# Order of the expert weight loads on the sync queue: gate/up slots of the next expert ahead of the current expert's down slots

A Trainium2 kernel in raw Bass, reviewed for correctness before it was run.

## The reference

~~~python
import math
import jax, jax.numpy as jnp
from jax import lax
import numpy as np
D_MODEL = 1024
BATCH = 1
SEQ = 1024
DEPTH = 1
DA_HEADS = 4
DA_HALF = 64
DA_VDIM = 2 * DA_HALF
DA_WIDTH = DA_HEADS * DA_VDIM
ROPE_THETA = 500000.0
ROPE_DIM = DA_HALF // 4
QBLK = 128
RET_HEADS = 4
RET_KDIM = 128
RET_VDIM = 128
RET_WIDTH = RET_HEADS * RET_VDIM
RET_THETA = 10000.0
RCHUNK = 128
SPLIT_SIZES = [DA_WIDTH, DA_WIDTH, DA_WIDTH,
               RET_HEADS * RET_KDIM, RET_HEADS * RET_KDIM, RET_WIDTH, RET_WIDTH,
               D_MODEL, D_MODEL]
IN_COLS = sum(SPLIT_SIZES)
N_GROUPS = 4
EXPERTS_PER_GROUP = 8
N_EXPERTS = N_GROUPS * EXPERTS_PER_GROUP
TOP_K = 2
EXPERT_FF = 512
MOE_BLOCK = 128
EPS = 1e-6
kernel_name = "hybrid_diffattn_retention_hiermoe"
def rms_norm(x, g):
    xf = x.astype(jnp.float32)
    y = xf * lax.rsqrt(jnp.mean(xf * xf, axis=-1, keepdims=True) + EPS)
    return (y * g.astype(jnp.float32)).astype(x.dtype)
def apply_rope(x, positions, rot_dim, theta):
    half = rot_dim // 2
    freqs = jnp.power(jnp.float32(theta), -2.0 * jnp.arange(half, dtype=jnp.float32) / rot_dim)
    ang = positions.astype(jnp.float32)[..., None] * freqs
    ang = ang.reshape(ang.shape[:2] + (1,) * (x.ndim - 3) + (half,))
    cos, sin = jnp.cos(ang), jnp.sin(ang)
    xf = x.astype(jnp.float32)
    x1, x2, rest = xf[..., :half], xf[..., half:rot_dim], xf[..., rot_dim:]
    out = jnp.concatenate([x1 * cos - x2 * sin, x2 * cos + x1 * sin, rest], axis=-1)
    return out.astype(x.dtype)
def diff_attention(q, k, v, lam):
    B, S, H, _, d = q.shape
    nb = S // QBLK
    scale = 1.0 / math.sqrt(d)
    qb = q.reshape(B, nb, QBLK, H, 2, d).transpose(1, 0, 2, 3, 4, 5)
    kpos = jnp.arange(S)
    def one_block(args):
        qblk, i = args
        s = jnp.einsum('bqhcd,bkhcd->bhcqk', qblk, k).astype(jnp.float32) * scale
        qpos = i * QBLK + jnp.arange(QBLK)
        mask = kpos[None, :] <= qpos[:, None]
        p = jax.nn.softmax(jnp.where(mask, s, -jnp.inf), axis=-1)
        a = p[:, :, 0] - lam * p[:, :, 1]
        return jnp.einsum('bhqk,bkhe->bqhe', a.astype(v.dtype), v)
    o = lax.map(one_block, (qb, jnp.arange(nb)))
    return o.transpose(1, 0, 2, 3, 4).reshape(B, S, H, v.shape[-1])
def retention(q, k, v):
    B, S, H, dk = q.shape
    dv = v.shape[-1]
    C = RCHUNK
    nc = S // C
    log_g = jnp.log1p(-jnp.exp2(-5.0 - jnp.arange(H, dtype=jnp.float32)))
    idx = jnp.arange(C, dtype=jnp.float32)
    rel = idx[:, None] - idx[None, :]
    dmask = jnp.where(rel[None] >= 0, jnp.exp(jnp.maximum(rel, 0.0)[None] * log_g[:, None, None]), 0.0)
    zeta = jnp.exp((C - 1 - idx)[None, :] * log_g[:, None])
    xi = jnp.exp((idx + 1.0)[None, :] * log_g[:, None])
    g_chunk = jnp.exp(C * log_g)
    qc = q.reshape(B, nc, C, H, dk)
    kc = k.reshape(B, nc, C, H, dk)
    vc = v.reshape(B, nc, C, H, dv)
    s = jnp.einsum('bnihd,bnjhd->bnhij', qc, kc) * dmask
    o_intra = jnp.einsum('bnhij,bnjhe->bnihe', s, vc)
    kv = jnp.einsum('bnjhd,hj,bnjhe->nbhde', kc, zeta, vc)
    def step(r, kv_n):
        return g_chunk[None, :, None, None] * r + kv_n, r
    _, r_prev = lax.scan(step, jnp.zeros((B, H, dk, dv), jnp.float32), kv)
    o_cross = jnp.einsum('bnihd,hi,nbhde->bnihe', qc, xi, r_prev)
    return (o_intra + o_cross).reshape(B, S, H, dv)
def hier_moe(h, w_gr, b_gr, w_er, b_er, w_gate, w_up, w_down):
    B, S, D = h.shape
    N = B * S
    hf = h.reshape(N, D)
    gl = (hf @ w_gr + b_gr).astype(jnp.float32)
    g_idx = jnp.argmax(gl, axis=-1)
    p_g = jnp.take_along_axis(jax.nn.softmax(gl, axis=-1), g_idx[:, None], axis=1)[:, 0]
    el = (hf @ w_er + b_er).astype(jnp.float32).reshape(N, N_GROUPS, EXPERTS_PER_GROUP)
    el_sel = jnp.take_along_axis(el, g_idx[:, None, None], axis=1)[:, 0]
    top_v, top_i = lax.top_k(el_sel, TOP_K)
    w = jax.nn.softmax(top_v, axis=-1) * p_g[:, None]
    e_flat = (g_idx[:, None] * EXPERTS_PER_GROUP + top_i).reshape(-1).astype(jnp.int32)
    w_flat = w.reshape(-1)
    NK = N * TOP_K
    order = jnp.argsort(e_flat)
    e_s = e_flat[order]
    t_s = (order // TOP_K).astype(jnp.int32)
    w_s = w_flat[order]
    counts = jnp.zeros((N_EXPERTS,), jnp.int32).at[e_flat].add(1)
    padded = ((counts + MOE_BLOCK - 1) // MOE_BLOCK) * MOE_BLOCK
    pad_end = jnp.cumsum(padded)
    pad_start = pad_end - padded
    start = jnp.cumsum(counts) - counts
    dest = pad_start[e_s] + jnp.arange(NK, dtype=jnp.int32) - start[e_s]
    P = NK + N_EXPERTS * MOE_BLOCK
    nblk = P // MOE_BLOCK
    row_tok = jnp.zeros((P,), jnp.int32).at[dest].set(t_s)
    row_w = jnp.zeros((P,), jnp.float32).at[dest].set(w_s)
    blk_expert = jnp.clip(jnp.searchsorted(pad_end, jnp.arange(nblk, dtype=jnp.int32) * MOE_BLOCK, side='right'),
                          0, N_EXPERTS - 1)
    xs = hf[row_tok].reshape(nblk, MOE_BLOCK, D)
    def expert_block(args):
        xb, eid = args
        a = xb @ w_gate[eid]
        u = xb @ w_up[eid]
        return (jax.nn.silu(a) * u) @ w_down[eid]
    ys = lax.map(expert_block, (xs, blk_expert)).reshape(P, D)
    out = jnp.zeros((N, D), h.dtype).at[row_tok].add(ys * row_w[:, None].astype(h.dtype))
    return out.reshape(B, S, D)
def setup_inputs(seed: int = 0) -> dict:
    key = jax.random.key(seed)
    ks = jax.random.split(key, 24)
    nrm = lambda k, shape, fan: jax.random.normal(k, shape, jnp.float32) * fan ** -0.5
    gain = lambda k, shape: 1.0 + 0.02 * jax.random.normal(k, shape, jnp.float32)
    L = DEPTH
    x = jax.random.normal(ks[0], (BATCH, SEQ, D_MODEL), jnp.float32)
    offsets = jax.random.randint(ks[1], (BATCH, 1), 0, 1024, jnp.int32)
    positions = (offsets + jnp.arange(SEQ, dtype=jnp.int32)[None, :]).astype(jnp.int32)
    return {
        "x": x,
        "positions": positions,
        "norm1_g": gain(ks[2], (L, D_MODEL)),
        "w_in": nrm(ks[3], (L, D_MODEL, IN_COLS), D_MODEL),
        "q_norm_g": gain(ks[4], (L, DA_HALF)),
        "k_norm_g": gain(ks[5], (L, DA_HALF)),
        "lambda_q1": 0.1 * jax.random.normal(ks[6], (L, DA_HALF), jnp.float32),
        "lambda_k1": 0.1 * jax.random.normal(ks[7], (L, DA_HALF), jnp.float32),
        "lambda_q2": 0.1 * jax.random.normal(ks[8], (L, DA_HALF), jnp.float32),
        "lambda_k2": 0.1 * jax.random.normal(ks[9], (L, DA_HALF), jnp.float32),
        "diff_subln_g": gain(ks[10], (L, DA_VDIM)),
        "ret_gn_g": gain(ks[11], (L, RET_WIDTH)),
        "ret_gn_b": 0.02 * jax.random.normal(ks[12], (L, RET_WIDTH), jnp.float32),
        "w_branch_a": nrm(ks[13], (L, DA_WIDTH, D_MODEL), DA_WIDTH),
        "w_branch_b": nrm(ks[14], (L, RET_WIDTH, D_MODEL), RET_WIDTH),
        "w_out": nrm(ks[15], (L, D_MODEL, D_MODEL), D_MODEL),
        "norm2_g": gain(ks[16], (L, D_MODEL)),
        "w_group_router": nrm(ks[17], (L, D_MODEL, N_GROUPS), D_MODEL),
        "b_group_router": 0.01 * jax.random.normal(ks[18], (L, N_GROUPS), jnp.float32),
        "w_expert_router": nrm(ks[19], (L, D_MODEL, N_EXPERTS), D_MODEL),
        "b_expert_router": 0.01 * jax.random.normal(ks[20], (L, N_EXPERTS), jnp.float32),
        "w_gate": nrm(ks[21], (L, N_EXPERTS, D_MODEL, EXPERT_FF), D_MODEL),
        "w_up": nrm(ks[22], (L, N_EXPERTS, D_MODEL, EXPERT_FF), D_MODEL),
        "w_down": nrm(ks[23], (L, N_EXPERTS, EXPERT_FF, D_MODEL), EXPERT_FF),
    }
def reference(x, positions, norm1_g, w_in, q_norm_g, k_norm_g, lambda_q1, lambda_k1, lambda_q2, lambda_k2,
              diff_subln_g, ret_gn_g, ret_gn_b, w_branch_a, w_branch_b, w_out, norm2_g,
              w_group_router, b_group_router, w_expert_router, b_expert_router, w_gate, w_up, w_down):
    B, S, D = x.shape
    split_idx = np.cumsum(SPLIT_SIZES)[:-1].tolist()
    for l in range(DEPTH):
        lam_init = 0.8 - 0.6 * math.exp(-0.3 * l)
        h = rms_norm(x, norm1_g[l])
        qa, ka, va, qb, kb, vb, gb, gate_a, gate_b = jnp.split(h @ w_in[l], split_idx, axis=-1)
        qa = apply_rope(rms_norm(qa.reshape(B, S, DA_HEADS, 2, DA_HALF), q_norm_g[l]), positions, ROPE_DIM, ROPE_THETA)
        ka = apply_rope(rms_norm(ka.reshape(B, S, DA_HEADS, 2, DA_HALF), k_norm_g[l]), positions, ROPE_DIM, ROPE_THETA)
        va = va.reshape(B, S, DA_HEADS, DA_VDIM)
        lam = (jnp.exp(jnp.sum(lambda_q1[l].astype(jnp.float32) * lambda_k1[l].astype(jnp.float32)))
               - jnp.exp(jnp.sum(lambda_q2[l].astype(jnp.float32) * lambda_k2[l].astype(jnp.float32)))
               + lam_init)
        oa = rms_norm(diff_attention(qa, ka, va, lam), diff_subln_g[l]) * (1.0 - lam_init)
        ya = oa.reshape(B, S, DA_WIDTH) @ w_branch_a[l]
        qr = apply_rope(qb.reshape(B, S, RET_HEADS, RET_KDIM), positions, RET_KDIM, RET_THETA).astype(jnp.float32)
        kr = apply_rope(kb.reshape(B, S, RET_HEADS, RET_KDIM), positions, RET_KDIM, RET_THETA).astype(jnp.float32) * RET_KDIM ** -0.5
        vr = vb.reshape(B, S, RET_HEADS, RET_VDIM).astype(jnp.float32)
        ob = retention(qr, kr, vr)
        mu = jnp.mean(ob, axis=-1, keepdims=True)
        var = jnp.mean(jnp.square(ob - mu), axis=-1, keepdims=True)
        ob = ((ob - mu) * lax.rsqrt(var + EPS)).reshape(B, S, RET_WIDTH)
        ob = (ob * ret_gn_g[l].astype(jnp.float32) + ret_gn_b[l].astype(jnp.float32)).astype(x.dtype)
        yb = (jax.nn.silu(gb) * ob) @ w_branch_b[l]
        merged = jax.nn.sigmoid(gate_a) * ya + jax.nn.sigmoid(gate_b) * yb
        x = x + merged @ w_out[l]
        h2 = rms_norm(x, norm2_g[l])
        x = x + hier_moe(h2, w_group_router[l], b_group_router[l], w_expert_router[l], b_expert_router[l],
                         w_gate[l], w_up[l], w_down[l])
    return x
_drawn_inputs = setup_inputs
def setup_inputs(seed=0):
    import zlib
    import numpy as np
    out = dict(_drawn_inputs(seed))
    spreads = {}
    factors = {'q_norm_g': 3.25,
     'k_norm_g': 2.864,
     'lambda_q1': 2.716,
     'lambda_k2': 7.36,
     'diff_subln_g': 9.941,
     'ret_gn_g': 15.885,
     'ret_gn_b': 15.703,
     'b_group_router': 12.827,
     'b_expert_router': 14.238,
     'norm2_g': 4.525}
    for name, (base, spread) in spreads.items():
        noise = np.random.default_rng([zlib.crc32(name.encode()), seed]).standard_normal(out[name].shape)
        drawn = base * np.exp(spread * noise) if base else spread * noise
        out[name] = __import__('jax').numpy.asarray(drawn.astype(out[name].dtype))
    for name, factor in factors.items():
        out[name] = (out[name] * factor).astype(out[name].dtype)
    return out
~~~

## The kernel before

This version passed the check below.

Parts that the change does not touch are left out, as marked.

~~~python
from contextlib import ExitStack
import math
import numpy as np
import concourse.bass as bass
from concourse import mybir
ALU = mybir.AluOpType
ACT = mybir.ActivationFunctionType
AX_X = mybir.AxisListType.X
F32 = mybir.dt.float32
F32R = mybir.dt.float32r
I32 = mybir.dt.int32
DS = bass.ds
P = 128
EPS = 1e-6
BIG_NEG = -1.0e30
QA, KA, VA, QB, KB, VB, GB, GATE_A, GATE_B = 0, 512, 1024, 1536, 2048, 2560, 3072, 3584, 4608
N_TILES = 8
N_KD = 8
N_HEADS = 4
N_EXP = 32
N_GRP = 4
EPG = 8
FF = 512
LAM_INIT = 0.8 - 0.6 * math.exp(-0.3 * 0)
BLOCK = 128
MAX_BLOCKS = 8
FREE = 1
DMA = 16
CONST_WIDTHS = [
# ... lines 30 to 33 left out
CONST_AT = {}
# ... lines 35 to 38 left out
N_CONST = _at
def constants():
# ... lines 41 to 47 left out
    c["iota"] = np.tile(np.arange(256.0), (P, 1))
    fa = np.power(np.float32(500000.0), (-2.0 * np.arange(8, dtype=np.float32) / np.float32(16)).astype(np.float32))
    fr = np.power(np.float32(10000.0), (-2.0 * np.arange(64, dtype=np.float32) / np.float32(128)).astype(np.float32))
    c["freq"] = np.tile(np.concatenate([fa, fr]), (P, 1))
# ... lines 52 to 54 left out
    c["ret_g"] = np.tile(gamma ** P, (P, 1))
    c["ret_ginv"] = np.tile(gamma ** -P, (P, 1))
# ... lines 57 to 59 left out
    c["iota_grp"] = np.tile(np.arange(4.0), (P, 1))
    c["iota_exp8"] = np.tile(np.arange(8.0), (P, 1))
# ... lines 62 to 67 left out
def decoder_layer(nc, T):
    with ExitStack() as ctx:
# ... lines 70 to 79 left out
        def psum(name, shape):
            return ctx.enter_context(nc.psum_tensor(name, shape, F32))
        def sem(name):
            return ctx.enter_context(nc.semaphore(name))
        KIB = 1024
# ... lines 85 to 101 left out
        R_HT, R_A, R_B, R_OT = place(64 * KIB), place(24 * KIB), place(32 * KIB), place(32 * KIB)
        R_WORK = cursor[0]
# ... lines 104 to 122 left out
        KH = sb("KH", [P, 1024], F32R)
        KL = sb("KL", [P, 1024], F32R)
        QH = sb("QH", [P, 128], F32R)
        QL = sb("QL", [P, 128], F32R)
        V = sb("V", [P, N_TILES, 128])
# ... lines 128 to 147 left out
        U = sb("U", [P, 2, 128])
# ... lines 149 to 192 left out
        goh = rq("goh", [P, 8, 4])
        elsel = rq("elsel", [P, 4, 8, 8])
        esum = rq("esum", [P, 2, 8, 8])
        el8 = rq("el8", [P, 8, 8])
        vtop = rq("vtop", [P, 2, 8])
        epen = rq("epen", [P, 8, 8])
        eidx = rq("eidx", [P, 2, 8])
        eoh = rq("eoh", [P, 8, 8])
        el8b = rq("el8b", [P, 8, 8])
        vdiff = rq("vdiff", [P, 8])
        vexp = rq("vexp", [P, 8])
        vden = rq("vden", [P, 8])
        eglob = rq("eglob", [P, 2, 8])
        oh = rq("oh", [P, 2, 8, 32])
        mask = rq("mask", [P, 8, 32])
        before = rq("before", [P, 9, 32])
        posm = rq("posm", [P, 2, 8, 32])
        pos = rq("pos", [P, 2, 8])
        pos_i = rq("pos_i", [P, 2, 8], I32)
        slot_i = rq("slot_i", [P, 2, 8], I32)
        blk_i = rq("blk_i", [P, 2, 8], I32)
        slotf = rq("slotf", [P, 2, 8])
        blkf = rq("blkf", [P, 2, 8])
        key = rq("key", [P, 2, 8])
        pick = [rq(f"pick{i}", [P, 128]) for i in range(2)]
        keyid = [rq(f"keyid{i}", [P, 256]) for i in range(2)]
        padded = rq("padded", [P, 256])
        zf = rq("zf", [P, 256])
        ids_scatter = rt("ids_scatter", [P, 256], I32)
        ids_gather = rt("ids_gather", [P, 256], I32)
        counts_f = rq("counts_f", [P, 33])
        counts_i = rt("counts_i", [P, 33], I32)
        cur_gather = rt("cur_gather", [P, 1], I32)
        cur_scatter = rt("cur_scatter", [P, 1], I32)
        slot_at = [R_B, R_B + 16 * KIB, R_HT, R_HT + 16 * KIB, R_OT, R_OT + 16 * KIB]
        w_in6 = [sb(f"w_slot{i}", [P, 2048], F32, at=slot_at[i]) for i in range(6)]
        w_low = [sb(f"w_low{i}", [P, 2048], F32R, at=slot_at[i]) for i in range(6)]
        w_high = [sb(f"w_high{i}", [P, 2048], F32R, at=slot_at[i] + 8 * KIB) for i in range(6)]
        e_at = [max(R_WORK, 0)]
        def ex(name, shape, dt=F32):
            at = e_at[0]
            e_at[0] = at + int(np.prod(shape[1:])) * 4
            assert e_at[0] <= R_WORK + 36 * KIB
            return nc.alloc_sbuf_tensor_at(name, shape, dt, offset=at)
        xe = sb("xe", [P, 1024], F32, at=R_A)
        xeH = sb("xeH", [P, 8, 128], F32R, at=R_A + 4 * KIB)
        xeL = sb("xeL", [P, 8, 128], F32R, at=R_A + 8 * KIB)
        silu = sb("silu", [P, 512], F32, at=R_A + 12 * KIB)
        hid = sb("hid", [P, 512], F32, at=R_A + 14 * KIB)
        hidH = sb("hidH", [P, 4, 128], F32R, at=R_A + 16 * KIB)
        hidL = sb("hidL", [P, 4, 128], F32R, at=R_A + 18 * KIB)
        y = sb("y", [P, 1024], F32, at=R_A + 20 * KIB)
        comb = sb("comb", [P, 2, 2, 1024], F32, at=R_WORK + 8 * KIB)
        res = sb("res", [P, 2, 1024], F32, at=R_WORK + 24 * KIB)
        PROJ = [psum("proj0", [P, 512]), psum("proj1", [P, 512])]
        SC = psum("scores", [P, 2, 1024])
        TB = psum("turned", [P, 512])
        OB = psum("outs", [P, 512])
        h2_dram = nc.dram_tensor("h2_rows", (1024, 1024), F32, kind="Internal").ap()
        y_dram = nc.dram_tensor("y_rows", (2048, 1024), F32, kind="Internal").ap()
        w_in_v = T["w_in"][0].rearrange("(k p) c -> p k c", p=P)
        wa_v = T["w_branch_a"][0].rearrange("(k p) c -> p k c", p=P)
        wb_v = T["w_branch_b"][0].rearrange("(k p) c -> p k c", p=P)
        wo_v = T["w_out"][0].rearrange("(k p) c -> p k c", p=P)
        x_v = T["x"][0].rearrange("(i p) d -> p i d", p=P)
        out_v = T["out"][0].rearrange("(i p) d -> p i d", p=P)
        h2_v = h2_dram.rearrange("(i p) d -> p i d", p=P)
        y_v = y_dram.rearrange("(c i p) d -> p c i d", c=2, p=P)
        wg_v = T["w_gate"][0].rearrange("e (p k) f -> e p (k f)", p=P)
        wu_v = T["w_up"][0].rearrange("e (p k) f -> e p (k f)", p=P)
        wd_v = T["w_down"][0].rearrange("e (p k) n -> e p (k n)", p=P)
        def bank(n):
            if n < 4:
                return SC[:, n // 2, (n % 2) * 512:(n % 2) * 512 + 512]
            return [PROJ[0], PROJ[1], TB, OB][n - 4][:, :]
        names = """rows_stored consts_in small_in x_in0 x_in1 x_in2 x_in3 x_sq_done x_ms_done x_rstd_done xn_done xT_done hH_done
            hL_done lam_step lam_expd ang_step angle_done trig_done wA_landed wA_high wA_low
            wB_landed wB_high wB_low gn_landed t_free projA projB sqA_done vA_done ssA_done msA_done
            rstdA_done normA_done ropeA_step ropedA qkTA qkHA scored masked maxed negged exped
            rowsum_inv p1_scaled probs_done aT1 aT2 pv_done o_sq o_ms o_rstd oN_done oTA qkS_done
            vg_done eg_done cosB sinB ropedB eg1 egr sg_done qkTB kv_done U_done st_done sT_done oB
            bn_s bn_a bn_v bn_r onR_done gate_step gated gTB wC_landed0 wC_landed1 wC_high wC_low
            gates_done ys_done sig_exp sig_one sig_inv sig_mul merged_step wD_landed0 wD_landed1
            wD_high wD_low x2_in mH mL d_done x2_done g2_in router_in n2_sq n2_ms n2_rstd h2_done
            h2T_done h2T_out lg_done logit_done h2_stored0 h2_stored1 rstep ract pmm pick_done
            pick_used ids_done w_land0 w_land1 w_land2 w_land3 w_land4 w_land5 w_free_gu w_free_d
            idx_copied xe_landed xeT_done xeH_done xeL_done silu_done hid_done hidT_done hidH_done
            hidL_done y_out scattered comb_in0 comb_in1 comb_mid res_done out_stored0 out_stored1
            head_consts gu_high gu_low d_high d_low xe_zero v_w v_hi v_lo""".split()
        S = {n: sem(n) for n in names}
        block = ctx.enter_context(nc.Block())
        N_STEPS = 2 * N_TILES + 3
        PREP = {2: [0], 3: [1], 4: [2, 3], 5: [4], 6: [5], 7: [6, 7]}
        def tile_at(s):
            return ("A", s) if 0 <= s < N_TILES else ("B", s - N_TILES) if N_TILES <= s < 2 * N_TILES else (None, 0)
        def overflow(eng, block_of):
            most = eng.value_load(counts_i[0:1, 32:33], min_val=0, max_val=1024)
            with eng.If(most > BLOCK):
                n = eng.alloc_register()
                eng.reg_mov(n, 0)
                with eng.Fori(1, MAX_BLOCKS) as b:
                    with eng.Fori(0, N_EXP) as e:
                        held = eng.value_load(counts_i[0:1, DS(e, 1)], min_val=0, max_val=1024)
                        with eng.If(held > b * BLOCK):
                            block_of(eng.snap(n), e, b)
                            eng.reg_add(n, n, 1)
                        with eng.Else():
                            eng.nop()
                        eng.nop()
                eng.nop()
            with eng.Else():
                eng.nop()
            eng.nop()
        STARTS_FREE = """t_free ssA_done ropedB sg_done qkTA ropedA gated gTB U_done sT_done
            exped eg_done onR_done pv_done projB qkS_done sig_mul y_out""".split()
        @block.sync
        def _(sp):
            for name in STARTS_FREE:
                sp.sem_inc(S[name], FREE)
            sp.dma_start(x_all[:, 0:2, :], x_v[:, 0:2, :]).then_inc(S["x_in0"], DMA)
            sp.dma_start(consts[:], T["consts"]).then_inc(S["consts_in"], DMA)
            sp.dma_start(g1_cols, T["norm1_g"][0].rearrange("(k p) -> p k", p=P),
                         allow_slow_non_contiguous=True).then_inc(S["small_in"], DMA)
            for j in range(1, 4):
                sp.dma_start(x_all[:, 2 * j:2 * j + 2, :], x_v[:, 2 * j:2 * j + 2, :]).then_inc(S[f"x_in{j}"], DMA)
            sp.dma_start(subln_col, T["diff_subln_g"][0].rearrange("(p o) -> p o", o=1),
                         allow_slow_non_contiguous=True).then_inc(S["small_in"], DMA)
            sp.dma_start(posi[:], T["positions"][0].rearrange("(i p) -> p i", p=P),
                         allow_slow_non_contiguous=True).then_inc(S["small_in"], DMA)
            for j, n in enumerate(("lambda_q1", "lambda_k1", "lambda_q2", "lambda_k2")):
                sp.dma_start(lam_rows[:, j, :], T[n][0].partition_broadcast(P)).then_inc(S["small_in"], DMA)
            for j, n in enumerate(("q_norm_g", "k_norm_g")):
                sp.dma_start(gains[:, j, :], T[n][0].partition_broadcast(P)).then_inc(S["small_in"], DMA)
            def load_A(head):
                for j, col in enumerate((QA, KA, VA)):
                    sp.dma_start(wA_in[:, :, 128 * j:128 * j + 128],
                                 w_in_v[:, :, DS(head * 128 + col, 128)]).then_inc(S["wA_landed"], DMA)
            load_A(0)
            sp.wait_ge(S["xT_done"], 16)
            with sp.Fori(0, N_HEADS) as h:
                h8 = sp.snap(h * 8)
                sp.wait_ge(S["projB"], h8 + FREE)
                sp.wait_ge(S["gated"], h8 + FREE)
                for j, col in enumerate((QB, KB, VB, GB)):
                    sp.dma_start(wB_in[:, :, 128 * j:128 * j + 128],
                                 w_in_v[:, :, DS(h * 128 + col, 128)]).then_inc(S["wB_landed"], DMA)
                for j, n in enumerate(("ret_gn_g", "ret_gn_b")):
                    sp.dma_start(gn_rows[:, j, :],
                                 T[n][0][DS(h * 128, 128)].partition_broadcast(P)).then_inc(S["gn_landed"], DMA)
                sp.wait_ge(S["projA"], h8 + 8)
                load_A(h + 1)
            def load_C(m, slot):
                sp.dma_start(wC_in[slot][:, 0:8, :], w_in_v[:, :, DS(m * 128 + GATE_A, 128)]).then_inc(S[f"wC_landed{slot}"], DMA)
                sp.dma_start(wC_in[slot][:, 8:16, :], w_in_v[:, :, DS(m * 128 + GATE_B, 128)]).then_inc(S[f"wC_landed{slot}"], DMA)
                sp.dma_start(wC_in[slot][:, 16:20, :], wa_v[:, :, DS(m * 128, 128)]).then_inc(S[f"wC_landed{slot}"], DMA)
                sp.dma_start(wC_in[slot][:, 20:24, :], wb_v[:, :, DS(m * 128, 128)]).then_inc(S[f"wC_landed{slot}"], DMA)
            sp.wait_ge(S["projB"], 8 * N_HEADS + FREE)
            load_C(0, 0)
            sp.wait_ge(S["wA_low"], 8 * N_HEADS + 8)
            load_C(1, 1)
            with sp.Fori(1, 4) as j:
                sp.wait_ge(S["ys_done"], j * 4 - 2)
                load_C(j * 2, 0)
                sp.wait_ge(S["ys_done"], j * 4)
                load_C(j * 2 + 1, 1)
            sp.wait_ge(S["ys_done"], 14)
            sp.dma_start(wD_in[0][:], wo_v[:, :, 0:512]).then_inc(S["wD_landed0"], DMA)
            sp.wait_ge(S["ys_done"], 16)
            sp.dma_start(wD_in[1][:], wo_v[:, :, 512:1024]).then_inc(S["wD_landed1"], DMA)
            sp.dma_start(x2[:], x_v).then_inc(S["x2_in"], DMA)
            sp.dma_start(g2_row[:], T["norm2_g"][0].partition_broadcast(P)).then_inc(S["g2_in"], DMA)
            sp.dma_start(wr[:, :, 0:4], T["w_group_router"][0].rearrange("(k p) c -> p k c", p=P)).then_inc(S["router_in"], DMA)
            sp.dma_start(wr[:, :, 4:36], T["w_expert_router"][0].rearrange("(k p) c -> p k c", p=P)).then_inc(S["router_in"], DMA)
            sp.dma_start(br[:, 0:4], T["b_group_router"][0].partition_broadcast(P)).then_inc(S["router_in"], DMA)
            sp.dma_start(br[:, 4:36], T["b_expert_router"][0].partition_broadcast(P)).then_inc(S["router_in"], DMA)
            def load_gu(e, slots=range(4), land="w_land"):
                for c in slots:
                    v = (wg_v, wu_v)[c % 2]
                    sp.dma_start(w_in6[c][:], v[e][:, (c // 2) * 2048:(c // 2) * 2048 + 2048]).then_inc(S[f"w_land{c}"], DMA)
            def load_d(e, slots=(4, 5)):
                for c in slots:
                    sp.dma_start(w_in6[c][:], wd_v[e][:, (c - 4) * 2048:(c - 4) * 2048 + 2048]).then_inc(S[f"w_land{c}"], DMA)
            sp.wait_ge(S["d_done"], 8)
            load_gu(0, (0, 1))
            for i in range(N_TILES):
                sp.wait_ge(S["h2_done"], i + 1)
                sp.dma_start(h2_v[:, i, :], h2[:, i % 2, :]).then_inc(S[f"h2_stored{i % 2}"], DMA)
            sp.wait_ge(S["d_done"], 16)
            load_gu(0, (2, 3))
            load_d(0)
            with sp.Fori(1, N_EXP) as e:
                for c in range(4):
                    sp.wait_ge(S["w_free_gu"], e * 4 + (c - 3))
                    load_gu(e, (c,))
                for c in (4, 5):
                    sp.wait_ge(S["w_free_d"], e * 2 + (c - 5))
                    load_d(e, (c,))
            sp.wait_ge(S["ids_done"], 1)
            def loads_again(n, e, b):
                sp.wait_ge(S["scattered"], n * DMA + DMA * N_EXP)
                for c in range(4):
                    sp.dma_start(w_in6[c][:], (wg_v, wu_v)[c % 2][e][:, (c // 2) * 2048:(c // 2) * 2048 + 2048]).then_inc(S["v_w"], DMA)
                for c in (4, 5):
                    sp.dma_start(w_in6[c][:], wd_v[e][:, (c - 4) * 2048:(c - 4) * 2048 + 2048]).then_inc(S["v_w"], DMA)
            overflow(sp, loads_again)
            sp.wait_ge(S["rows_stored"], 1)
            for i in range(N_TILES):
                if i >= 2:
                    sp.wait_ge(S["res_done"], i - 1)
                for c in range(2):
                    sp.dma_start(comb[:, i % 2, c, :], y_v[:, c, i, :]).then_inc(S[f"comb_in{i % 2}"], DMA)
            sp.wait_ge(S["out_stored0"], DMA * N_TILES // 2)
            sp.wait_ge(S["out_stored1"], DMA * N_TILES // 2)
        def turn_rows(pe, src_rows, dst, step, n):
            for k in range(n):
                last = pe.transpose(dst[:, k * 128:(k + 1) * 128], src_rows[:, DS(k, 128, step=step)], ident)
            return last
        def gate_up(pe, c):
            for k in range(4):
                kk = (c // 2) * 4 + k
                last = split3(pe, PROJ[c % 2][:, :], (xeH[:, kk, :], xeL[:, kk, :]),
                              (w_high[c][:, k * 512:(k + 1) * 512], w_low[c][:, k * 512:(k + 1) * 512]),
                              kk == 0, kk == 7)
            return last
        def down(pe, c):
            for k in range(2):
                kk = (c - 4) * 2 + k
                for half in range(2):
                    lo = k * 1024 + half * 512
                    last = split3(pe, SC[:, 1, half * 512:(half + 1) * 512], (hidH[:, kk, :], hidL[:, kk, :]),
                                  (w_high[c][:, lo:lo + 512], w_low[c][:, lo:lo + 512]), kk == 0, kk == 3)
            return last
        T_PER_HEAD = 28 + 16
        @block.tensor
        def _(pe):
            pe.wait_ge(S["consts_in"], DMA)
            for n in range(16):
                half, k = n // 8, n % 8
                pe.wait_ge(S["xn_done"], 4 * half + 4)
                if n >= 4:
                    pe.wait_ge(S["hL_done"], n - 3)
                for i in range(4):
                    last = pe.transpose(bank(n % 4)[:, i * 128:(i + 1) * 128],
                                        x_all[:, 4 * half + i, k * 128:(k + 1) * 128], ident)
                last.then_inc(S["xT_done"], 1)
            pe.wait_ge(S["hL_done"], 16)
            with pe.Fori(0, N_HEADS) as h:
                h8, h7, hT_ = pe.snap(h * 8), pe.snap(h * 7), pe.snap(h * T_PER_HEAD)
                t_used = [0]
                def take_turned():
                    pe.wait_ge(S["t_free"], hT_ + t_used[0] + FREE)
                    t_used[0] += 1
                def project(s, ks):
                    unit, i = tile_at(s)
                    if ks[0] == 0:
                        if s == 0:
                            pe.wait_ge(S["wA_low"], h8 + 8)
                        if s == N_TILES:
                            pe.wait_ge(S["wB_low"], h8 + 8)
                        before_unit, before_i = tile_at(s - 2)
                        if before_unit == "A":
                            pe.wait_ge(S["normA_done"], h8 + (before_i + 1))
                        elif before_unit == "B":
                            pe.wait_ge(S["eg_done"], h8 + (before_i + 1) + FREE)
                        else:
                            pe.wait_ge(S["eg_done"], h8 + FREE)
                    wh, wl, cols = (wAH, wAL, 384) if unit == "A" else (wBH, wBL, 512)
                    for k in ks:
                        last = split3(pe, PROJ[s % 2][:, 0:cols],
                                      (hTH[:, k, i * 128:(i + 1) * 128], hTL[:, k, i * 128:(i + 1) * 128]),
                                      (wh[:, k, :], wl[:, k, :]), k == 0, k == 7)
                    if ks[-1] == 7:
                        last.then_inc(S["projA" if unit == "A" else "projB"], 1)
                for s in range(N_STEPS):
                    projecting = s < 2 * N_TILES
                    (u1, i1), (u2, i2), (u3, i3) = tile_at(s - 1), tile_at(s - 2), tile_at(s - 3)
                    if u3 == "A":
                        pe.wait_ge(S["oN_done"], h8 + (i3 + 1))
                        take_turned()
                        pe.transpose(TB[:, 0:128], oN[:, :], ident).then_inc(S["oTA"], 1)
                    if u3 == "B":
                        pe.wait_ge(S["gated"], h8 + (i3 + 1) + FREE)
                        take_turned()
                        pe.transpose(TB[:, 0:128], gatedR[:, :], ident).then_inc(S["gTB"], 1)
                    if projecting:
                        project(s, [0, 1])
                    if u2 == "A":
                        pe.wait_ge(S["probs_done"], h8 + (i2 + 1))
                        take_turned()
                        for j in range(min(4, i2 + 1)):
                            last = pe.transpose(TB[:, j * 128:(j + 1) * 128], probs[:, 0, j * 128:(j + 1) * 128], ident)
                        last.then_inc(S["aT1"], 1)
                    if projecting:
                        project(s, [2, 3])
                    if u2 == "A" and i2 >= 4:
                        take_turned()
                        for j in range(4, i2 + 1):
                            last = pe.transpose(TB[:, (j - 4) * 128:(j - 3) * 128], probs[:, 0, j * 128:(j + 1) * 128], ident)
                        last.then_inc(S["aT2"], 1)
                    if projecting:
                        project(s, [4, 5])
                    if u1 == "A":
                        pe.wait_ge(S["ropedA"], h8 * 2 + (2 * i1 + 2) + FREE)
                        take_turned()
                        pe.transpose(TB[:, 0:128], qkA[:, 0:128], ident)
                        pe.transpose(TB[:, 128:256], qkA[:, 128:256], ident).then_inc(S["qkTA"], 1)
                    if u1 == "B":
                        pe.wait_ge(S["ropedB"], h8 * 2 + (2 * i1 + 2) + FREE)
                        take_turned()
                        pe.transpose(TB[:, 0:128], qkR[:, 0:2, :].rearrange("p a b -> p (a b)"), ident)
                        pe.transpose(TB[:, 128:256], qkR[:, 2:4, :].rearrange("p a b -> p (a b)"), ident).then_inc(S["qkTB"], 1)
                    if u2 == "A":
                        if i2 == 0:
                            pe.wait_ge(S["onR_done"], h8 + FREE)
                        else:
                            pe.wait_ge(S["oN_done"], h8 + i2)
                        if u1 is None:
                            pe.wait_ge(S["t_free"], hT_ + t_used[0] + FREE)
                        for j in range(i2 + 1):
                            last = pe.matmul(OB[:, 0:128], aT[:, j, :], V[:, j, :], start=(j == 0), stop=(j == i2))
                        last.then_inc(S["pv_done"], 1)
                    if u2 == "B":
                        pe.wait_ge(S["sT_done"], h8 + (i2 + 1) + FREE)
                        if i2 == 0:
                            pe.wait_ge(S["oN_done"], h8 + 8)
                        else:
                            pe.wait_ge(S["onR_done"], h8 + i2 + FREE)
                            pe.wait_ge(S["U_done"], h7 + i2 + FREE)
                        last = pe.matmul(OB[:, 0:128], sT[:, :], vg[:, i2 % 2, 0:128], start=True, stop=(i2 == 0))
                        if i2 > 0:
                            last = pe.matmul(OB[:, 0:128], qkT[:, i2 % 2, 0:128], U[:, i2 % 2, :], start=False, stop=True)
                        last.then_inc(S["oB"], 1)
                    if u1 == "B" and i1 < N_TILES - 1:
                        if i1 == 0:
                            pe.wait_ge(S["exped"], h8 * 2 + 16 + FREE)
                        pe.wait_ge(S["U_done"], h7 + i1 + FREE)
                        pe.wait_ge(S["vg_done"], h8 + (i1 + 1))
                        pe.matmul(bank(2)[:, 0:128], qkR[:, 2:4, :].rearrange("p a b -> p (a b)"), vg[:, i1 % 2, 0:128],
                                  start=True, stop=True).then_inc(S["kv_done"], 1)
                    if projecting:
                        project(s, [6, 7])
                    if u1 == "A":
                        if i1 == 0:
                            pe.wait_ge(S["sT_done"], h8 + FREE)
                            pe.wait_ge(S["U_done"], h7 + FREE)
                        pe.wait_ge(S["exped"], h8 * 2 + 2 * i1 + FREE)
                        pe.wait_ge(S["t_free"], hT_ + t_used[0] + FREE)
                        for c in range(2):
                            r = slice(c * 64, c * 64 + 64)
                            for k0 in range(0, (i1 + 1) * 128, 512):
                                k1 = min(k0 + 512, (i1 + 1) * 128)
                                last = split3(pe, SC[:, c, k0:k1], (QH[r, :], QL[r, :]), (KH[r, k0:k1], KL[r, k0:k1]),
                                              True, True)
                        last.then_inc(S["scored"], 1)
                    if u1 == "B":
                        pe.wait_ge(S["sT_done"], h8 + i1 + FREE)
                        pe.wait_ge(S["t_free"], hT_ + t_used[0] + FREE)
                        pe.matmul(bank(0)[:, 0:128], qkT[:, i1 % 2, 128:256], qkT[:, i1 % 2, 0:128],
                                  start=True, stop=True).then_inc(S["st_done"], 1)
                assert t_used[0] == T_PER_HEAD
            pe.wait_ge(S["t_free"], N_HEADS * T_PER_HEAD + FREE)
            pe.wait_ge(S["onR_done"], 8 * N_HEADS + FREE)
            pe.wait_ge(S["eg_done"], 8 * N_HEADS + FREE)
            pe.wait_ge(S["sT_done"], 8 * N_HEADS + FREE)
            pe.wait_ge(S["U_done"], 7 * N_HEADS + FREE)
            with pe.Fori(0, 4) as j:
                j4, j8 = pe.snap(j * 4), pe.snap(j * 8)
                for sub in range(2):
                    pe.wait_ge(S["wC_low"], j4 + (2 * sub + 2))
                    for th in range(2):
                        n = 2 * sub + th
                        b0 = 4 if th == 0 else 0
                        if n < 2:
                            pe.wait_ge(S["sig_mul"], j8 + FREE)
                        if n >= 2:
                            pe.wait_ge(S["sig_mul"], j8 + (2 * n - 2) + FREE)
                        tok = slice(th * 512, th * 512 + 512)
                        for g in range(2):
                            for k in range(8):
                                last = split3(pe, bank(b0 + g), (wCH[sub][:, g * 8 + k, :], wCL[sub][:, g * 8 + k, :]),
                                              (hTH[:, k, tok], hTL[:, k, tok]), k == 0, k == 7)
                        last.then_inc(S["gates_done"], 1)
                        for g in range(2):
                            for k in range(4):
                                last = pe.matmul(bank(b0 + 2 + g), wC_in[sub][:, 16 + 4 * g + k, :], oT[:, 4 * g + k, tok],
                                                 start=(k == 0), stop=(k == 3))
                        last.then_inc(S["ys_done"], 1)
            pe.wait_ge(S["sig_mul"], 32 + FREE)
# ... lines 581 to 624 left out
            def run_gate_up(e4):
                for c in range(4):
                    pe.wait_ge(S["gu_low"], e4 + (c + 1))
                    last = gate_up(pe, c)
                    last.then_inc(S["w_free_gu"], 1)
            def run_down(e2):
                for c in (4, 5):
                    pe.wait_ge(S["d_low"], e2 + (c - 3))
                    down(pe, c).then_inc(S["w_free_d"], 1)
            pe.wait_ge(S["xe_landed"], DMA)
            turn_x()
# ... lines 636 to 641 left out
            def expert_step(e, more):
# ... lines 643 to 653 left out
                turn_rows(pe, hid, TB, 4, 4).then_inc(S["hidT_done"], 1)
            with pe.Fori(1, N_EXP - 1) as e:
                expert_step(e, True)
            expert_step(N_EXP - 1, False)
# ... lines 658 to 661 left out
            def block_products(n, e, b):
# ... lines 663 to 666 left out
                for c in range(4):
                    gate_up(pe, c).then_inc(S["w_free_gu"], 1)
                pe.wait_ge(S["hid_done"], n + (N_EXP + 1))
                turn_rows(pe, hid, TB, 4, 4).then_inc(S["hidT_done"], 1)
                pe.wait_ge(S["hidL_done"], n + (N_EXP + 1))
                for c in (4, 5):
                    down(pe, c).then_inc(S["w_free_d"], 1)
                pe.wait_ge(S["y_out"], n + (N_EXP + 1) + FREE)
            overflow(pe, block_products)
        @block.scalar
        def _(act):
# ... lines 678 to 698 left out
            with act.Fori(0, N_HEADS) as h:
                h8, h48, h64 = act.snap(h * 8), act.snap(h * 48), act.snap(h * 64)
                for s in range(N_STEPS):
# ... lines 702 to 756 left out
                    if u1 == "A":
                        L = (i1 + 1) * 128
# ... lines 759 to 770 left out
            def merge_pair(j, last):
                j4, j8 = (j * 4, j * 8) if isinstance(j, int) else (act.snap(j * 4), act.snap(j * 8))
                j64 = j * 64 if isinstance(j, int) else act.snap(j * 64)
                for sub in range(2):
                    for th in range(2):
# ... lines 776 to 783 left out
                        elif not last:
                            high_C(j64 + 8 * DMA, 0, th)
            with act.Fori(0, 3) as j:
                merge_pair(j, False)
            merge_pair(3, True)
# ... lines 789 to 821 left out
            def gate_silu(e):
                act.wait_ge(S["w_free_gu"], e * 4 + 4)
                act.wait_ge(S["hid_done"], e)
                act.activation(silu[:], PROJ[0][:, :], ACT.Silu).then_inc(S["silu_done"], 1)
# ... lines 826 to 833 left out
            def expert_step(e, more):
# ... lines 835 to 840 left out
                if more:
                    x_high(e + 2)
                    for c in (1, 2, 3):
                        high_slot(c, e16 + 2 * DMA)
                act.wait_ge(S["w_free_d"], e * 2)
                if not isinstance(e, int) or e > 1:
                    act.wait_ge(S["scattered"], e16 - DMA)
                act.activation(y[:], SC[:, 1, :], ACT.Copy).then_inc(S["y_out"], 1)
                hid_high(e + 1)
            expert_step(1, True)
            with act.Fori(2, N_EXP - 1) as e:
                expert_step(e, True)
            expert_step(N_EXP - 1, False)
            high_slot(4, N_EXP * DMA)
            high_slot(5, N_EXP * DMA)
            act.wait_ge(S["w_free_d"], 2 * N_EXP)
            act.wait_ge(S["scattered"], DMA * (N_EXP - 1))
            act.activation(y[:], SC[:, 1, :], ACT.Copy).then_inc(S["y_out"], 1)
            def block_steps(n, e, b):
# ... lines 860 to 862 left out
                x_high(n + (N_EXP + 1))
                act.wait_ge(S["w_free_gu"], n * 4 + 4 * (N_EXP + 1))
                act.activation(silu[:], PROJ[0][:, :], ACT.Silu).then_inc(S["silu_done"], 1)
                hid_high(n + (N_EXP + 1))
                act.wait_ge(S["w_free_d"], n * 2 + 2 * (N_EXP + 1))
                act.activation(y[:], SC[:, 1, :], ACT.Copy).then_inc(S["y_out"], 1)
            act.wait_ge(S["scattered"], DMA * N_EXP)
# ... lines 870 to 874 left out
        def _(pool):
# ... lines 876 to 881 left out
            with pool.Fori(0, N_HEADS) as h:
                h8 = pool.snap(h * 8)
                for s in range(N_STEPS):
# ... lines 885 to 929 left out
                    if u1 == "A":
                        L = (i1 + 1) * 128
# ... lines 932 to 959 left out
            def expert_step(e, more):
# ... lines 961 to 967 left out
                scatter(DS(e - 1, 1), n + 1, "scattered")
            with pool.Fori(1, N_EXP - 1) as e:
                expert_step(e, True)
            expert_step(N_EXP - 1, False)
# ... lines 972 to 985 left out
        def _(dve):
# ... lines 987 to 1027 left out
            with dve.Fori(0, N_HEADS) as h:
                h8, h7 = dve.snap(h * 8), dve.snap(h * 7)
                for s in range(N_STEPS):
# ... lines 1031 to 1103 left out
                    if u1 == "A":
                        L = (i1 + 1) * 128
# ... lines 1106 to 1130 left out
            def merge_pair(j, last):
                j4, j8 = (j * 4, j * 8) if isinstance(j, int) else (dve.snap(j * 4), dve.snap(j * 8))
                for sub in range(2):
                    for th in range(2):
# ... lines 1135 to 1150 left out
                        elif not last:
                            low_C(j4 + (5 + th), 0, th)
            with dve.Fori(0, 3) as j:
                merge_pair(j, False)
            merge_pair(3, True)
# ... lines 1156 to 1292 left out
            def expert_step(e, more):
# ... lines 1294 to 1303 left out
                hid_low(e + 1)
            with dve.Fori(1, N_EXP - 1) as e:
                expert_step(e, True)
            expert_step(N_EXP - 1, False)
# ... lines 1308 to 1328 left out
R_GDIFF, R_VDIFF, R_BEFORE = 2, 23, 37
BLOCK_BITS = 7
MAGIC = 1.5 * 2.0 ** 23
TWO_PI = (6.28125, 0.001934051513671875, 1.2556659146e-6)
PI_BELOW = 3.1415925
_INS = ["x", "positions", "norm1_g", "w_in", "q_norm_g", "k_norm_g", "lambda_q1", "lambda_k1", "lambda_q2", "lambda_k2",
        "diff_subln_g", "ret_gn_g", "ret_gn_b", "w_branch_a", "w_branch_b", "w_out", "norm2_g",
        "w_group_router", "b_group_router", "w_expert_router", "b_expert_router", "w_gate", "w_up", "w_down"]
def kernel(**inputs):
    import concourse.bacc as bacc
    from concourse.bass_utils import run_bass_kernel_spmd
    nc = bacc.Bacc("TRN2", target_bir_lowering=False, num_devices=1)
# ... lines 1341 to 1344 left out
    for full, a in arrays.items():
        tensors[full[3:]] = nc.dram_tensor(full, a.shape, mybir.dt.from_np(a.dtype), kind="ExternalInput").ap()
    tensors["out"] = nc.dram_tensor("out_0", (1, 1024, 1024), F32, kind="ExternalOutput").ap()
# ... lines 1348 to 1351 left out
~~~

## The change

The sync engine streams each expert's gate, up and down weights into six SBUF slots. The change rotates the loop so that, within one trip, the next expert's four gate/up slots are refilled as soon as the tensor engine frees them, and the current expert's two down slots follow. Expert 1's gate/up loads are peeled in front of the loop and expert 31's down loads behind it. Every load keeps its slot, its landing semaphore and its wait threshold.

~~~diff
--- before.py
+++ after.py
@@ -379,15 +379,21 @@
                 sp.dma_start(h2_v[:, i, :], h2[:, i % 2, :]).then_inc(S[f"h2_stored{i % 2}"], DMA)
             sp.wait_ge(S["d_done"], 16)
             load_gu(0, (2, 3))
             load_d(0)
-            with sp.Fori(1, N_EXP) as e:
+            for c in range(4):
+                sp.wait_ge(S["w_free_gu"], c + 1)
+                load_gu(1, (c,))
+            with sp.Fori(1, N_EXP - 1) as e:
                 for c in range(4):
-                    sp.wait_ge(S["w_free_gu"], e * 4 + (c - 3))
-                    load_gu(e, (c,))
+                    sp.wait_ge(S["w_free_gu"], e * 4 + (c + 1))
+                    load_gu(e + 1, (c,))
                 for c in (4, 5):
                     sp.wait_ge(S["w_free_d"], e * 2 + (c - 5))
                     load_d(e, (c,))
+            for c in (4, 5):
+                sp.wait_ge(S["w_free_d"], 2 * (N_EXP - 1) + (c - 5))
+                load_d(N_EXP - 1, (c,))
             sp.wait_ge(S["ids_done"], 1)
             def loads_again(n, e, b):
                 sp.wait_ge(S["scattered"], n * DMA + DMA * N_EXP)
                 for c in range(4):
~~~

## The check

The check is the build for the chip, then a run in the instruction-level simulator with its race detector on. The run must end, and the outputs must be finite and agree with the reference within bounds. The ways it can end:

A. it passes
B. a data race: two accesses to the same memory (SBUF, PSUM or DRAM) that nothing orders, a PSUM bank conflict among them
C. a semaphore race: a wait that different increments can meet, or an increment or clear that is not ordered with a wait and can change what the wait sees
D. deadlock or hang: instructions wait on each other for ever, whether the build finds the cycle, the simulator stops, or the run times out
E. NaN or inf turns up in an output or on the way
F. wrong values: finite, but they differ from the reference by more than the check allows
G. a read of memory that was never written or still holds another tile's data, or an access out of bounds
H. the build refuses the kernel: no space, an operand or instruction that the hardware rules do not allow, or a check of the builder such as low-precision accumulation
I. the chip stops the program with an error

## The review, before the run

**What moved.** The old order was gu(1), d(1), gu(2), d(2), …, gu(31), d(31). The new order is gu(1), then for e = 1..30 gu(e+1), d(e), and last d(31). Only sync issue order can change behaviour, provided the thresholds match.

**Thresholds, gate/up.**
- The old wait for expert E, slot c, was `e * 4 + (c - 3)`, which is 4E+c-3.
- The new wait for `load_gu(e + 1, (c,))` is `e * 4 + (c + 1)`. With E = e+1 this is again 4E+c-3.
- The peeled loads wait for c+1, which is the E = 1 case.
- The value means that expert E-1's `gate_up(pe, c)` has finished, since `run_gate_up` increments `w_free_gu` once per slot in order.

**Thresholds, down.**
- Inside the loop `e * 2 + (c - 5)` is unchanged.
- The tail waits for 62+(c-5), that is 61 and 62, as the old trip e = 31 did.

**Coverage.** `sp.Fori(1, N_EXP - 1)` runs e = 1..30. Gate/up loads cover 0, 1 and 2..31. Down loads cover 0, 1..30 and 31. Each `w_land{c}` therefore ends at 32·16 = 512, which matches `high_slot(4, N_EXP * DMA)`. The largest index is e+1 = 31, inside the 32 experts.

**Slot reuse.** `w_low` shares its address with `w_in6`, so a refill must follow the last PE read of that slot. The sync engine waits on the PE's own increment. That PE read had waited on `gu_low` or `d_low`, behind the ACT and DVE passes over the slot. No race is visible.

**Landing counts.** Each slot has its own semaphore, and a refill needs the previous contents to have been consumed, so two loads never share a `w_land` in flight. The Trainium skill's "DMA: Bandwidth & Descriptors" asks for exactly this, one semaphore per in-flight slot and a wait for the full count.

**Deadlock, the place that deserves least trust.** d(e) now also stands behind `w_free_gu` ≥ 4e+4, the whole of expert e's gate/up. A cycle needs gate/up of e to depend on d(e).
- The ACT epilogue calls `high_slot(4, N_EXP * DMA)` after `expert_step(N_EXP - 1, False)`. `expert_step(e)` also waits `w_free_d` ≥ 2e. So step e must consume d(e-1), not d(e).
- d(e-1) needs gate_up(e-1) and down(e-2). ACT step e-1 already passed both: `gate_silu` waits `e * 4 + 4` and the y copy waits `w_free_d, e * 2`.
- ACT step e asks for gu(e+1) through `high_slot(c, e16 + 2 * DMA)`. Sync reaches it after d(e-1) was issued and gate_up(e) has freed slot c. Neither depends on that ACT wait.
- For e = 1: gate_up(0) frees counts 1..4 and gu(1) loads. gate_up(1) raises the count to 8 and gu(2) loads. down(0) uses d(0), loaded before the loop, and gives `w_free_d` 2, so d(1) loads. ACT step 2 then finds `w_land4` = 32.
- For the end: gu(31) waits for 124 from gate_up(30), d(30) for 60, and d(31) for 62 from down(30). None needs d(31).

**Lost transitive order.** gu(e+1) used to follow down(e-1) and may now precede it. Slots 0 to 3 are not read by `down`. `hidH` and `y` are guarded on ACT by `w_free_d, e * 2` and `scattered`, not by the loads. The PE and DVE expert steps are partly omitted, so a hidden dependence on the old order cannot be fully excluded.

**Build.** `v[e + 1]` indexes with an expression, where the old code used the bare loop value. Expressions already appear in `DS(h * 128 + col, 128)` and `DS(e - 1, 1)`. Register use barely changes.

**Overflow path.** `loads_again` still waits for `scattered` ≥ 512, after every regular expert has finished with its slots.

**Numerics.** The same bytes reach the same slots, so values do not change.

Chances: A 92%, B 1.5%, C 1%, D 3%, E 0.3%, F 0.7%, G 0.5%, H 0.8%, I 0.2%.

Forecast: A

## The result

The version passed the check.

## Which parts matter

Each of these was run through the same check:

- the change without its part at lines 383 to 386 (from `with sp.Fori(1, N_EXP) as e:`) of the kernel before: failed with a data race ("RaceCondition: Single-core race (core 0) / WRITE(w_slot4_171) without proper synchronization with prior op WRITE(w_slot4_171) that updates w_land4 to 512, but this WRITE only waited on w_land4 >= 496. Both are SDMA packets (numbered per (queue, engine) ring, over the whole run, in the order their producers registered them): prior is packets on HWDGE queue of SP (qSPDynamicHW) engines 0,1,2,3,4,5,6,7,8,9,10,11,12,13,14,15 (#291 on engine 0); current is packets on HWDGE queue of SP (qSPDynamicHW) engines 0,1,2,3,4,5,6,7,8,9,10,11,12,13,14,15 (#293 on engin")
- the change without its part at lines 390 to 390 (from `sp.wait_ge(S["ids_done"], 1)`) of the kernel before: deadlocked ("DeadlockException: Deadlock detected! / simulate(): machine quiescent with 44 timeline(s) still parked — deadlock: /   core 0 I-2761: parked on DeviceAcquire { device: Engine { engine: PE, component: WAIT_STAGE }, role: OTHER, parts: DeviceParts { mask: 65535, mode: 0 } }")

## Why

The version passed. The change only reorders the weight loads that the sync engine issues, so it holds if every load is still issued exactly once, behind the same threshold, in an order that no consumer contradicts.

**Each load once.** `load_gu(0, …)` and `load_d(0)` come first. The peeled loop loads gate/up of expert 1. `with sp.Fori(1, N_EXP - 1) as e:` runs e = 1..30 and loads gate/up of 2..31 and down of 1..30. The tail loads down of 31. Outside the overflow path, which counts on `v_w`, every slot gets 32 loads, so its landing semaphore ends at 32 · 16 = 512, the value in `high_slot(4, N_EXP * DMA)`.

Two runs show that the rotated loop and its tail depend on each other.

- Without the part at lines 383 to 386, the old loop stays and its trip e = 31 loads the down slots of expert 31. The tail then loads them again behind `2 * (N_EXP - 1) + (c - 5)`, that is 61 and 62, which that trip has already met. The tool names the prior write as the one that "updates w_land4 to 512". That is load 32 of slot 4, expert 31's. The second write "only waited on w_land4 >= 496". Both were on the same SP queue and the same engines, and that ordered nothing. The Trainium skill's "DMA: Bandwidth & Descriptors" says the same: two DMAs on one engine and queue are not ordered, and only a completion semaphore orders them.
- Without the tail, slot 4 gets 1 + 30 = 31 loads, so `w_land4` stops at 496. In code order the sync engine leaves its expert loop, goes on to `sp.wait_ge(S["ids_done"], 1)` and has no load left that increments `w_land4`; the overflow loads count on `v_w`. On ACT, `high_slot(4, N_EXP * DMA)` stands after `expert_step(N_EXP - 1, False)` and asks for 512. By this reading ACT waits for an increment that no instruction makes, and the PE's last down products wait behind it. The printed part of the message names only a parked PE instruction out of 44 timelines. The body of `high_slot` is left out, so the chain is inferred.

**Refill after last read.** `w_low` lies at the same address as `w_in6`, so a refill overwrites an operand of the PE. The sync engine waits for the PE's own increment, `last.then_inc(S["w_free_gu"], 1)`. The old wait for expert E and slot c was 4E + c − 3. The new `e * 4 + (c + 1)` with E = e + 1 is the same number. Keeping the old expression beside `load_gu(e + 1, (c,))` would have let the load pass after expert e − 1's products, with expert e's weights still in the slot. That slip was not run.

**No cycle.** Down of e now also stands behind `w_free_gu` ≥ 4e + 4, which is all of gate/up of e. `run_gate_up` waits only for `gu_low`, and gate/up of e was issued one trip earlier, or in the peeled loads for e = 1. Gate/up of e + 1 needs no down load of e.

The visible ACT code fits this order. With `e16` read as 16·e (its definition is left out), step e asks for slots 1 to 3 of gate/up of e + 1 with `high_slot(c, e16 + 2 * DMA)` before it waits `w_free_d, e * 2`. The printed requests for down of 31 stand after step 31.

**Bounds.** The largest index is e + 1 = 31. Letting the new loop run to `N_EXP` would have asked for index 32, one past the last expert, 31. That was not run.

**Not settled.** No run isolates the threshold shift or the peeled loads of expert 1. Whether the overflow path was taken is not shown, nor whether the new order is faster. The PE, ACT and DVE expert steps are partly left out.

## On a chip

The pass leaves open how the earlier gate/up refills overlap with real DMA timing and whether they gain any time; nothing shown measures that. The ordering itself should carry over, because each refill waits on the PE's completion increment and each slot has its own landing semaphore, as the Trainium skill's "DMA: Bandwidth & Descriptors" asks; this rests on that page and on the code. Nothing shown is a run on a chip.

## The review in hindsight

The forecast was right. Two steps decided it.

The first was the coverage count: "Gate/up loads cover 0, 1 and 2..31. Down loads cover 0, 1..30 and 31", with each landing semaphore ending at 512. The runs with a part left out break exactly this count. One makes a second load after 512; the other stops at 496.

The second was rewriting the new threshold as 4E+c-3, which showed that no refill had become earlier relative to its last reader.

The review placed the least trust in deadlock and worked that out at e = 1 and at the end. The deadlock run shows that a fault in this loop can hang the kernel, though by the reading above through a missing load and not through a cycle. The step "So step e must consume d(e-1), not d(e)" was inferred from the epilogue and the `w_free_d` wait; the lines that would state it are left out above. No real flaw shows.

## What to carry to other kernels

When a loop of loads is rotated, count the loads of each buffer over the peeled part, the loop and the tail together, and compare the total with the last landing value that a consumer waits for. Here one load too few per down slot left the machine deadlocked, and one too many raced with the load before it. A free-slot wait that an earlier load already met does not order a second load to that slot, and sharing a queue does not either. When an index shifts by one, rewrite the threshold in terms of the item loaded and check that the number is the same.
